# A change to a kernel

A Trainium2 kernel in Tile. Each change is traced through the code before it is run; then its result is given, and at the end why.

## The inputs

From the reference program:

~~~python
D_MODEL = 1024
BATCH = 1
SEQ = 2048
DEPTH = 1
GRID_W = 64
CTX_LEN = 256
HG_DIM = 128
HG_WIDTH = D_MODEL // 2
HG_HEADS = HG_WIDTH // HG_DIM
MLP_WIDTH = D_MODEL - HG_WIDTH
MLP_HEADS = 4
MLP_DIM = MLP_WIDTH // MLP_HEADS
MLP_CHUNK = 128
SCAN_CHUNK = 32
MIX_WIDTH = HG_WIDTH + MLP_WIDTH
PROJ_WIDTH = 5 * HG_WIDTH + 2 * MLP_WIDTH
D_FF = 2816
CONV_W = 3
EPS = 1e-6
kernel_name = "hybrid_hgrn2_gmlp_dit_prefix"
_drawn_inputs = setup_inputs
def setup_inputs(seed: int = 0) -> dict:
    key = jax.random.key(seed)
    ks = jax.random.split(key, 22)
    nrm = jax.random.normal
    L, D, F = DEPTH, D_MODEL, D_FF
    return {
        "x": nrm(ks[0], (BATCH, SEQ, D), jnp.float32),
        "c": nrm(ks[1], (BATCH, D), jnp.float32),
        "ctx": nrm(ks[2], (BATCH, CTX_LEN, D), jnp.float32),
        "c_ctx": nrm(ks[3], (D,), jnp.float32),
        "w_ada": nrm(ks[4], (L, D, 6 * D), jnp.float32) * (0.5 * D ** -0.5),
        "b_ada": nrm(ks[5], (L, 6 * D), jnp.float32) * 0.02,
        "norm_mix": 1.0 + 0.1 * nrm(ks[6], (L, D), jnp.float32),
        "norm_ffn": 1.0 + 0.1 * nrm(ks[7], (L, D), jnp.float32),
        "w_in": nrm(ks[8], (L, D, PROJ_WIDTH), jnp.float32) * D ** -0.5,
        "lb_logits_fwd": nrm(ks[9], (L, HG_WIDTH), jnp.float32),
        "lb_logits_bwd": nrm(ks[10], (L, HG_WIDTH), jnp.float32),
        "hg_norm": 1.0 + 0.1 * nrm(ks[11], (L, HG_WIDTH), jnp.float32),
        "sgu_norm_g": 1.0 + 0.1 * nrm(ks[12], (L, MLP_WIDTH), jnp.float32),
        "sgu_norm_b": 0.02 * nrm(ks[13], (L, MLP_WIDTH), jnp.float32),
        "w_spatial": nrm(ks[14], (L, MLP_HEADS, MLP_CHUNK, MLP_CHUNK), jnp.float32) * MLP_CHUNK ** -0.5,
        "b_spatial": 1.0 + 0.1 * nrm(ks[15], (L, MLP_HEADS, MLP_CHUNK), jnp.float32),
        "w_out": nrm(ks[16], (L, MIX_WIDTH, D), jnp.float32) * MIX_WIDTH ** -0.5,
        "w_up": nrm(ks[17], (L, D, 2 * F), jnp.float32) * D ** -0.5,
        "conv_w": nrm(ks[18], (L, CONV_W, CONV_W, F), jnp.float32) / CONV_W,
        "conv_b": 0.02 * nrm(ks[19], (L, F), jnp.float32),
        "w_down": nrm(ks[20], (L, F, D), jnp.float32) * F ** -0.5,
        "norm_final": 1.0 + 0.1 * nrm(ks[21], (D,), jnp.float32),
    }
def setup_inputs(seed=0):
    import zlib
    import numpy as np
    out = dict(_drawn_inputs(seed))
    spreads = {}
    factors = {'ctx': 200.0,
     'c_ctx': 123.725,
     'hg_norm': 3.737,
     'sgu_norm_g': 3.804,
     'sgu_norm_b': 25.181,
     'b_spatial': 3.641,
     'conv_b': 8.0}
    for name, (base, spread) in spreads.items():
        noise = np.random.default_rng([zlib.crc32(name.encode()), seed]).standard_normal(out[name].shape)
        drawn = base * np.exp(spread * noise) if base else spread * noise
        out[name] = __import__('jax').numpy.asarray(drawn.astype(out[name].dtype))
    for name, factor in factors.items():
        out[name] = (out[name] * factor).astype(out[name].dtype)
    return out
~~~

## The kernel

This version passes the check below. Parts that the changes do not touch are left out, as marked.

~~~python
from contextlib import ExitStack, nullcontext
import numpy as np
import concourse.bass as bass
from concourse import mybir
from concourse.masks import make_identity
from concourse._compat import with_exitstack
F32 = mybir.dt.float32
F32R = mybir.dt.float32r
BF16 = mybir.dt.bfloat16
U8 = mybir.dt.uint8
AF = mybir.ActivationFunctionType
ALU = mybir.AluOpType
PSUM = bass.MemoryType.PSUM
DRAM = bass.MemoryType.DRAM
P = 128
D = 1024
NK = D // P
SEQ = 2048
TH = SEQ // 2
NCH = TH // P
# ... lines 21 to 23 left out
FF = 2816
NF = FF // P
# ... lines 26 to 29 left out
AL = 512
def level_masks():
    i = np.arange(P)
    m = []
    for b in LV:
        same = (i[:, None] // (2 * b)) == (i[None, :] // (2 * b))
        opp = (i[:, None] // b) != (i[None, :] // b)
        m.append(same & opp)
    m.append(np.eye(P, dtype=bool))
    return np.ascontiguousarray(np.stack(m, 1).reshape(P, 8 * P).astype(np.float32))
def view(t, off, dims):
    return bass.AP(t.tensor, t.offset + off, [list(t.ap[0])] + [list(d) for d in dims])
# ... lines 42 to 53 left out
class Kept:
    def __init__(self, engine, pin):
        self.engine, self.pin = engine, pin
    def __getattr__(self, name):
        f = getattr(self.engine, name)
        return lambda *a, **kw: self.pin(f(*a, **kw))
@with_exitstack
def tile_trunk(ctx, tc, x, c, cx, c_ctx, w_ada, b_ada, norm_mix, norm_ffn, w_in, hg_norm, sgu_g, sgu_b,
               w_sp, b_sp, w_out, w_up, conv_w, conv_b, w_down, norm_final, masks, out):
    nc = tc.nc
    V, S, G, T = nc.vector, nc.scalar, nc.gpsimd, Tensor(nc.tensor)
    ld = nc.sync.dma_start
    st = nc.sync.dma_start
    pin = tc.keep_in_program_order
    x = x[0]
    w_ada, w_in, w_out, w_up, w_down = w_ada[0], w_in[0], w_out[0], w_up[0], w_down[0]
    cst = ctx.enter_context(tc.tile_pool(name="cst", bufs=1))
    dr = ctx.enter_context(tc.tile_pool(name="dr", bufs=1, space=DRAM))
# ... lines 72 to 74 left out
    G.memset(ones, 1.0)
    vec = cst.tile([P, 50], F32, name="vec")
    taps = cst.tile([P, 9 * NF], F32, name="taps")
    mhalf = cst.tile([P, 8], F32, name="mhalf")
    G.memset(mhalf, -0.5)
    nmix, nffn, hgn, sgg, sgb, cvb = (vec[:, 0:8], vec[:, 8:16], vec[:, 16:20], vec[:, 20:24], vec[:, 24:28], vec[:, 28:50])
    a1 = cst.tile([P, 2, 8], F32, name="a1")
    s1 = cst.tile([P, 2, 8], F32, name="s1")
    a2 = cst.tile([P, 8], F32, name="a2")
    s2 = cst.tile([P, 8], F32, name="s2")
    cs2 = cst.tile([P, 8, 2], F32, name="cs2")
    g_d = dr.tile([2, D], F32, name="g_d")
    oT_d = [dr.tile([P, NK, TH], F32, name=f"oT{hh}") for hh in range(2)]
# ... lines 88 to 94 stand in the diff
        keep(G.tensor_scalar(out=r[:, :n], in0=ss, scalar1=scale, scalar2=bias, op0=ALU.mult, op1=ALU.add))
        r2 = pool.tile([P, 8], F32, tag="rs2", name="rs2") if out is None else out
        G.tensor_tensor(out=r2[:, :n], in0=r[:, :n], in1=mhalf[:, :n], op=ALU.pow)
        return r2
    def split(hi, lo, raw, eng=None, keep=lambda i: i):
        keep(S.copy(hi, raw))
        (eng or G).tensor_sub(lo, raw, hi.bitcast(F32))
    def mm3(ps, lhi, llo, rhi, rlo, first, last):
# ... lines 103 to 105 left out
    class Pump:
        def __init__(self):
            self.tasks, self.soon, self.at = [], [], 0.0
        def add(self, g):
            self.tasks.append(g)
        def later(self, fn, wait):
            self.soon.append((T.t + wait, fn))
        def step(self):
            while self.tasks:
                try:
                    wait = next(self.tasks[0])
                except StopIteration:
                    self.tasks.pop(0)
# ... lines 119 to 136 left out
    hg_q, bg_q = Pump(), Pump()
    def slot():
        hg_q.slot()
        bg_q.slot()
    es1, esh, esk, esw = ExitStack(), ExitStack(), ExitStack(), ExitStack()
    with es1:
        ps = es1.enter_context(tc.tile_pool(name="ps1", bufs=1, space=PSUM, reuse_waits="tile"))
        p1 = es1.enter_context(tc.tile_pool(name="p1", bufs=1, reuse_waits="tile"))
        pm = es1.enter_context(tc.tile_pool(name="pm", bufs=1, reuse_waits="tile"))
        pk = esk.enter_context(tc.tile_pool(name="pk", bufs=1, side="right", reuse_waits="tile"))
        ph = esh.enter_context(tc.tile_pool(name="ph", bufs=1, side="right", reuse_waits="tile"))
        wa = [p1.tile([P, NK, TH], F32, tag=t, name="wa", align_bytes=AL) for t in ("xl", "xh")]
        wsT = pm.tile([P, NH, P], F32, name="wsT")
        rh = pm.tile([P, NH, P], F32, name="rh")
        msk = pm.tile([P, 8, P], U8, name="msk")
        hf = [pm.tile([P, P], F32, name=f"hf{h}") for h in range(NH)]
        hb = [pm.tile([P, P], F32, name=f"hb{h}") for h in range(NH)]
        tb0 = [pm.tile([P, NCH], F32, name=f"tb0_{h}") for h in range(NH)]
        def bank(tag):
            return ps.tile([P, 512], F32, tag=tag, name=tag, bufs={"pj": 3, "sc": 2, "mi": 3}[tag])
        def raw_tile():
            return p1.tile([P, D], F32, tag="raw", name="raw", bufs=3)
        w_raw, w_free = {}, [0, 1]
        def load_raw(key):
            raw = raw_tile().rearrange("p (k c) -> p k c", c=P)
            ld(raw, w_in[:, key[0]:key[0] + P].rearrange("(k p) c -> p k c", p=P))
            w_raw[key] = raw
        def split_w(key):
            if key not in w_raw:
                load_raw(key)
            raw, at = w_raw.pop(key), w_free.pop(0)
            hi = p1.tile([P, NK, P], F32R, tag=f"whi{at}", name="whi", align_bytes=AL)
            lo = p1.tile([P, NK, P], F32R, tag=f"wlo{at}", name="wlo", align_bytes=AL)
            split(hi, lo, raw, V)
            return hi, lo, at
        def x_sums():
            return pm.tile([P, 8], F32, tag="xss", name="xss", bufs=2)
        def x_square(xs, ss, i0=0, keep=pin):
            for i, xt in enumerate(xs):
                jk = pm.tile([P, D], BF16, tag="acc", name="xjk")
                keep(S.activation(jk, xt, AF.Square, accum_out=ss[:, i0 + i:i0 + i + 1]))
        def x_scale(xs, ss, keep=pin):
            r = rstd(pm, ss[:, :len(xs)], len(xs), 1.0 / D, keep=keep)
            for i, xt in enumerate(xs):
                keep(V.tensor_scalar(out=xt, in0=xt, scalar1=r[:, i:i + 1], scalar2=None, op0=ALU.mult))
        def x_mod(pt, which, k, hi, lo, n, eng):
            fl = pm.tile([P, 512], F32, tag="sig", name="xfl", bufs=2)
            V.tensor_scalar(out=fl[:, :n], in0=pt, scalar1=a1[:, which, k:k + 1], scalar2=s1[:, which, k:k + 1],
                            op0=ALU.mult, op1=ALU.add)
# ... lines 186 to 188 left out
        cc = pm.tile([P, 2, 8], F32, name="cc")
        ld(cc[:, 0, :], c[0].rearrange("(p k) -> p k", k=8))
        ld(cc[:, 1, :], c_ctx.rearrange("(p k) -> p k", k=8))
        sg = pm.tile([P, 2, 8], F32, name="sg")
# ... lines 193 to 195 left out
        xc = [raw_tile() for i in range(2)]
        acc = ph.tile([P, 2, 512], F32, tag="qs", name="acc")
        G.memset(acc, 0.0)
        def load_ada(g, qs=(0, 1)):
            for q in (qs,) if isinstance(qs, int) else qs:
                t = wa[g // 2][:, 4 * (g % 2) + 2 * q:4 * (g % 2) + 2 * q + 2, :]
                wts[g, q] = t.rearrange("p a (b e) -> p (a b) e", e=512)
                ld(wts[g, q], wv[:, 4 * q:4 * q + 4, g * 512:(g + 1) * 512])
        bc = pm.tile([P, 16], F32, name="bc")
# ... lines 205 to 209 left out
        def ada_rows(g, tag):
            rows[g] = pm.tile([2, 512], F32, tag=tag, name="rows", bufs=2)
            S.copy(rows[g], pa.pop(g)[:2, :])
# ... lines 213 to 217 left out
        def ada_sums(w, k0, k1):
            for k in range(k0, k1):
                V.scalar_tensor_tensor(out=acc[:, w, :], in0=wts[1, k // 4][:, k % 4, :], scalar=cs2[:, k, w:w + 1],
                                       in1=acc[:, w, :], op0=ALU.mult, op1=ALU.add)
        def ada_ones(w, to, o):
            for j in range(4):
                T.matmul(to[:, o + 2 * j:o + 2 * j + 2], acc[:, w, j * P:(j + 1) * P], ones[:, :2], start=True, stop=True)
            put_ada(1, to[:, o:o + 8].rearrange("p (j u) -> p u j", u=2)[:, :1, :], w, w + 1)
        def put_ada(g, cols, w0, w1):
            sl = slice(4 * (g % 2), 4 * (g % 2) + 4)
            dst = (s1, a1)[g // 2][:, w0:w1, sl]
            V.tensor_add(dst, cols, view(bc, 4 * g, [[0, w1 - w0], [1, 4]]))
            if g > 1:
                V.tensor_mul(dst, dst, view(vec, sl.start, [[0, w1 - w0], [1, 4]]))
        chl = pk.tile([P, NK, CTX], F32R, tag="F", name="ch", align_bytes=AL)
        cll = ph.tile([P, NK, CTX], F32R, tag="Q", name="cl", align_bytes=AL)
        def ctx_mod(k):
            pt = pct[k // 2][:, (k % 2) * 256:(k % 2) * 256 + 256]
            sc, sh = a1[:, 1, k:k + 1], s1[:, 1, k:k + 1]
            fl = pm.tile([P, 512], F32, tag="sig", name="xfl", bufs=2)
            if k < 4:
                S.activation(fl[:, :CTX], pt, AF.Identity, bias=sh, scale=sc)
                S.copy(chl[:, k, :], fl[:, :CTX])
            else:
                S.activation(chl[:, k, :], pt, AF.Identity, bias=sh, scale=sc)
                V.tensor_scalar(out=fl[:, :CTX], in0=pt, scalar1=sc, scalar2=sh, op0=ALU.mult, op1=ALU.add)
# ... lines 244 to 250 left out
        xg = [ph.tile([P, D], F32, tag=t, name="xg", bufs=2) for t in ("vt", "vt", "sgt", "sgt")]
        x_rows = [x[i * P:(i + 1) * P, :] for i in range(2 * NCH)]
# ... lines 253 to 452 left out
            def f(n0, n, pj):
                S.activation(F[:, d_t, n0:n0 + n], pj, AF.Sigmoid)
                S.activation(K[:, d_k, n0:n0 + n], pj, AF.Sigmoid, scale=-1.0)
            return f
        def sink_gate_x(F, K, d_t, d_k):
            def f(n0, n, pj):
                S.activation(F[:, d_t, n0:n0 + n], pj, AF.Sigmoid)
                if d_k == 0:
                    o = view(K, n0, [[TH + 1, 2], [2, n // 2]])
                else:
                    o = view(K, n0 + TH, [[1 - TH, 2], [2, n // 2]])
                S.activation(o, pj.rearrange("p (m h) -> p h m", h=2), AF.Sigmoid, scale=-1.0)
# ... lines 465 to 486 left out
            def f(n0, n, pj):
                vc = pm.tile([P, 512], F32, tag="vv", name="vv", bufs=2)
                S.copy(vc[:, :n], pj)
                def g():
                    pt = bank("mi")
                    for i in range(n // P):
                        T.transpose(pt[:, i * P:(i + 1) * P], vc[:, i * P:(i + 1) * P], ident)
                    S.copy(vt[:, n0:n0 + n], pt[:, :n])
                hg_q.later(g, 2.2)
            return f
        def ctx_state(h, F, K, vt):
# ... lines 498 to 507 left out
            kt = ph.tile([P, 512], F32, tag="on", name="ckt", bufs=2)
            S.copy(kt, pt)
            yield 2.0
            pd = bank("mi")
# ... lines 512 to 529 left out
        cS = ph.tile([P, 4, CTX], F32, tag="S", name="cS")
# ... lines 531 to 617 left out
            return ph.tile([P, 512], F32, tag="on", name="on", bufs=2)
# ... lines 619 to 645 left out
        def hg(hh, h, F, K, qs, vt, sgt):
# ... lines 647 to 652 left out
            sc = ph.tile([P, NCH, P], F32, tag="S", name="sc")
            for g in range(0, NCH, 4):
# ... lines 655 to 658 left out
                S.copy(sc[:, g:g + 4, :], pb.rearrange("p (c t) -> p c t", t=P))
            done.add((hh, h, "diag"))
            yield 3.6
            tot = F
            for l, B in enumerate(LV):
# ... lines 664 to 668 left out
                for g in range(0, NCH, 4):
                    pb = bank("sc")
                    for i in range(4):
                        off = (g + i) * P
                        o = pb[:, i * P:(i + 1) * P]
                        if B < 4:
                            o = view(pb, i * P, [[B, 2], [2 * B, P // (2 * B)], [1, B]])
                        T.matmul(o, K[:, 0, off:off + P], view(Q, off, dims), start=True, stop=True)
                    V.copy_predicated(sc[:, g:g + 4, :], view(msk, l * P, [[0, 4], [1, P]]),
# ... lines 678 to 685 left out
            for d in range(2):
                for g in range(0, TH, 512):
# ... lines 688 to 691 left out
                    S.copy(kt[:, d, g:g + 512], pt)
            if (hh, h) == (1, NH - 1):
                wo_early("K")
            done.add((hh, h, "keys"))
            yield 2.5
            gates_done()
            fs = ph.tile([P, NCH + 1, P], F32, tag="fs", name="fs")
            bs_ = ph.tile([P, NCH + 1, P], F32, tag="bst", name="bs_")
            for d, dst, o in ((0, fs, 1), (1, bs_, 0)):
                for g in range(0, NCH, 4):
                    pd = bank("mi")
                    for i in range(4):
                        sl = slice((g + i) * P, (g + i + 1) * P)
                        T.matmul(pd[:, i * P:(i + 1) * P], kt[:, d, sl], vt[:, sl], start=True, stop=True)
                    S.copy(dst[:, o + g:o + g + 4, :], pd.rearrange("p (c t) -> p c t", t=P))
# ... lines 707 to 712 left out
            else:
                S.copy(tb0[h], tot[:, 0, :])
                st(dh_d[h], bs_[:, :NCH, :].rearrange("p c t -> p (c t)"))
                st(qb_d[h], Q[:, 0, :])
                st(sg_d[h], sgt)
            yield 7.0 if hh == 1 else 4.0
            on = []
            for g in range(0, NCH, 4):
                po = bank("mi")
                for i in range(4):
                    ch = g + i
                    sl = slice(ch * P, (ch + 1) * P)
# ... lines 725 to 729 left out
                if hh == 1:
                    if g == 0:
                        gates_done()
                    on.append(o_tile())
                    S.copy(on[-1], po)
                    on[-1] = on[-1], o_norm(on[-1])
                else:
                    ot = pm.tile([P, 512], F32, tag="ot", name="op", bufs=2)
                    S.copy(ot, po)
                    st(op_d[h][:, g * P:g * P + 512], ot)
# ... lines 740 to 743 left out
        def wo_load(t):
            ld(t.bitcast(F32), wo_d[:, len(wo)])
            wo.append(t)
        def wo_early(tag):
            wo_load(pk.tile([P, 2, D], F32R, tag=tag, name="wo", bufs=2 if tag == "K" else 1, align_bytes=AL))
        def deferred(h):
            Qb = ph.tile([P, 2, TH], F32, tag="Q", name="Qb", align_bytes=AL)[:, 0, :]
            sgt = ph.tile([P, NCH + 1, P], F32, tag="fs", name="sgb")[:, :NCH, :].rearrange("p c t -> p (c t)")
            op = ph.tile([P, TH], F32, tag="S", name="op")
            bs_ = ph.tile([P, NCH + 1, P], F32, tag="bst", name="bs2")
            ld(bs_[:, :NCH, :], dh_d[h].rearrange("p (c t) -> p c t", t=P))
            ld(Qb, qb_d[h])
            ld(op, op_d[h])
            ld(sgt, sg_d[h])
# ... lines 758 to 761 left out
            for g in range(0, NCH, 4):
# ... lines 763 to 766 left out
                sl = slice(g * P, g * P + 512)
                if g == 0:
                    gates_done()
                on.append(o_tile())
# ... lines 771 to 775 left out
        def ada_block(e):
            col = 2 * D + e * 512
            acc = pm.tile([P, 512], F32, tag="acc", name="acc")
            G.memset(acc, 0.0)
            ld(acc[0:1, :], b_ada[0:1, col:col + 512])
            for k in range(0, 8, 2):
                wt = raw_tile().rearrange("p (k c) -> p k c", k=2)
                ld(wt, w_ada[:, col:col + 512].rearrange("(p k) e -> p k e", k=8)[:, k:k + 2, :])
                for i in range(2):
                    V.scalar_tensor_tensor(out=acc, in0=wt[:, i, :], scalar=cs2[:, k + i, 0:1], in1=acc,
                                           op0=ALU.mult, op1=ALU.add)
# ... lines 787 to 790 left out
            if e in (0, 1, 6, 7):
                T.matmul(pa[:1, :], ones[:, :1], acc, start=True, stop=True)
                gr = pm.tile([P, 512], F32, tag="ot", name="gr", bufs=2)
                S.copy(gr[:1, :], pa[:1, :])
                st(g_d[e // 6:e // 6 + 1, hf_ * 512:hf_ * 512 + 512], gr[:1, :])
            else:
                for j in range(4):
                    T.matmul(pa[:, 2 * j:2 * j + 2], acc[:, j * P:(j + 1) * P], ones[:, :2], start=True, stop=True)
                if e in (2, 3):
                    V.tensor_copy(s2[:, hf_ * 4:hf_ * 4 + 4], pa[:, 0:8:2])
                else:
                    V.scalar_tensor_tensor(out=a2[:, hf_ * 4:hf_ * 4 + 4], in0=pa[:, 0:8:2], scalar=1.0,
                                           in1=nffn[:, hf_ * 4:hf_ * 4 + 4], op0=ALU.add, op1=ALU.mult)
            yield 0.0
        def w_out_ops():
            for k in range(NK):
                for n in range(2):
                    cl = slice(n * 512, n * 512 + 512)
                    raw = raw_tile()
                    w, g = raw[:, :512], raw[:, 512:]
                    ld(w, w_out[k * P:(k + 1) * P, cl])
                    ld(g, g_d[0:1, cl].broadcast_to([P, 512]))
                    yield 5.0
                    hi = pm.tile([P, 512], F32, tag="acc", name="wo_hi")
                    V.tensor_mul(w, w, g)
                    split(hi.bitcast(F32R), g.bitcast(F32R), w, V)
# ... lines 817 to 834 stand in the diff
                S.activation(t, pj, AF.Sigmoid)
                V.scalar_tensor_tensor(out=dst[:, n0:n0 + n], in0=pj, scalar=scale, in1=t, op0=ALU.mult, op1=ALU.mult)
            return f
        def head(hh, h):
            prev = (hh, h - 1) if h else (hh - 1, NH - 1)
            before = (hh, h - 2) if h > 1 else (hh - 1, NH - 2 + h)
            t = {}
            def pre_v():
# ... lines 843 to 850 left out
                    need(hg_q, (prev[0], prev[1], "diag"))
                t["qs"] = ph.tile([P, TH], F32, tag="qs", name="qs")
            def pre_g():
                if prev[0] >= 0:
                    need(hg_q, (prev[0], prev[1], "keys"))
                else:
                    need(bg_q, "x1")
                    for e in range(8):
# ... lines 859 to 865 stand in the diff
                hg_q.add(marked(hg(hh, h, t["F"], t["K"], t["qs"], t["vt"], t["sgt"]), (hh, h, "end")))
                if hh == 1:
                    hg_q.add(deferred(h))
            front = tile_banks(4 * HW + h * P, lambda: silu(t["sgt"], 1.0), TH, pre_v)
            front += tile_banks(2 * HW + h * P, lambda: sink_v(t["vt"]))
            front += tile_banks(3 * HW + h * P, lambda: silu(t["qs"], float(P) ** -0.5), TH, pre_q)
            ff = tile_banks(0 * HW + h * P, lambda: sink_gate_x(t["F"], t["K"], 1, 0), TH, pre_g)
            fb = tile_banks(1 * HW + h * P, lambda: sink_gate_x(t["F"], t["K"], 0, 1))
            return front, [ff[0], fb[0], ff[1], fb[1]], post
        def sgu_banks(hh, h):
            t = {}
            def pre():
                need(bg_q, "misc")
# ... lines 879 to 889 left out
        xa = [(front[0][0], 0, 512, front[0][3], lambda p=front[0][4]: (need(bg_q, "x0a"), p())),
              (front[1][0], 512, 512, front[1][3], lambda: need(bg_q, "x0b"))]
        parts = {"c": ctx_banks, "g": xa, "v": front[2:4], "q": front[4:6], "s": sgu_banks(0, 0), "t": sgu_banks(0, 1)}
        seq = []
        for item in "c c c c c c g c g v c v q c q s c s s c s t c t t t".split():
            seq.append(parts[item].pop(0))
# ... lines 896 to 903 left out
        for item in "f1 v2 b1 f2 u2 b2 f3 v3 u3 b3".split():
# ... lines 905 to 908 left out
            elif item[0] == "b":
# ... lines 910 to 915 left out
        for q in range(0, TH, 512):
            for k in range(0, NK, 2):
                ld(xh[:, k:k + 2, q:q + 512].bitcast(F32), xh_d[:, k:k + 2, q:q + 512])
                ld(xl[:, k:k + 2, q:q + 512].bitcast(F32), xl_d[:, k:k + 2, q:q + 512])
# ... lines 920 to 930 left out
        def open_wo():
            hg_q.drain()
            gates_done()
            bg_q.drain()
            esh.close()
            pw = esw.enter_context(tc.tile_pool(name="pw", bufs=1, side="right", reuse_waits="tile"))
            first_o.append(lambda: pw.tile([P, 2, NK, P], F32R, tag="o", name="o", align_bytes=AL))
            early = len(wo)
            def load():
                raw = raw_tile().rearrange("p (k c) -> p k c", c=P)
                ld(raw, oT_d[0][:, :, 0:P])
                for k in range(early, NK):
                    wo.append(pw.tile([P, 2, D], F32R, name=f"wo{k}", align_bytes=AL))
                for n in range(2):
                    sl = slice(n * 512, n * 512 + 512)
                    for k in range(early, NK):
                        ld(wo[k][:, :, sl].bitcast(F32), wo_d[:, k, :, sl])
                yield 17.0
                o = first_o[0]()
                split(o[:, 0], o[:, 1], raw, V, pin)
                first_o.append(o)
                yield 0.0
            bg_q.add(load())
# ... lines 954 to 962 left out
        bg_q.drain()
# ... lines 964 to 981 left out
    def raw_tile2(j):
        return px.tile([P, 4, 2 * P], F32, tag=f"raw{j}", name="raw")
    class Unit:
        def __init__(self, hh, kind, p, slots):
            self.slots = slots
            self.hh, self.kind, self.f = hh, kind, 2 * p
            self.raw, self.A, self.s2 = [], {}, None
        def load_half(self, k):
            col = self.f * P + (FF if self.kind == "g" else 0)
            raw = raw_tile2(self.slots[k])
            ld(raw, w_up[k * 512:(k + 1) * 512, col:col + 2 * P].rearrange("(k p) c -> p k c", p=P))
            self.raw.append(raw)
# ... lines 994 to 996 left out
        def prep(self, i):
            a11, a21 = self.raw[0][:, :, :P], self.raw[0][:, :, P:]
            a12, a22 = (self.raw[1][:, :, :P], self.raw[1][:, :, P:]) if i else (None, None)
# ... lines 1000 to 1005 left out
            if i == 0:
                G.tensor_sub(a21, a11, a21)
            elif i == 1:
                pin(G.tensor_sub(self.s2, a22, a21))
            elif i == 2:
                G.tensor_add(a11, self.s2, a11)
            elif i == 3:
                G.tensor_sub(a12, a12, self.s2)
    units = []
    for hh in range(2):
        order = [("g", 0), ("g", 1)]
        for p in range(2, NF // 2):
            order += [("g", p), ("a", p - 2)]
        order += [("a", NF // 2 - 2), ("a", NF // 2 - 1)]
# ... lines 1020 to 1023 left out
        at = first[n] if n < 2 else [14 * (n // 2) + 2 * i + 3 * (n % 2) for i in range(7)]
# ... lines 1025 to 1039 left out
    with tc.tile_pool(name="po", bufs=1, reuse_waits="tile") as po:
        def second_norm(hh, g0, xs, ss, bank_, first, step):
# ... lines 1042 to 1045 left out
            cl = slice(g0 // 2 * P, g0 // 2 * P + P)
# ... lines 1047 to 1073 left out
        tiles = [(0, g) for g in range(NCH)] + [(1, g) for g in range(NCH)]
        nt_ = len(tiles)
        def fetch_o(t):
            hh, g = tiles[t]
            raw = raw_tile2(2 * (t % 2 == 0)).rearrange("p a b -> p (a b)").rearrange("p (k c) -> p k c", c=P)
# ... lines 1079 to 1084 left out
        def fetch_x(t):
            xt = raw_tile2(2 if t == nt_ - 1 else 1 + 2 * (t % 2))
# ... lines 1087 to 1089 left out
        xts = {0: fetch_x(0)}
        ops = {0: first_o[1]}
        xs = []
        for t, (hh, g) in enumerate(tiles):
# ... lines 1094 to 1104 left out
            pd = dbank()
            o = ops.pop(t)
            for n in range(2):
                for k in range(NK):
                    mm3(pd[:, n, :], o[:, 0, k, :], o[:, 1, k, :], wo[k][:, 0, n * 512:(n + 1) * 512],
                        wo[k][:, 1, n * 512:(n + 1) * 512], k == 0, k == NK - 1)
                    if t + 1 < nt_ or n == 0 and k < 4:
                        bg_q.slot()
# ... lines 1113 to 1115 left out
            xn = v_tile()[:, :D]
            V.tensor_add(xn, pd.rearrange("p a b -> p (a b)"), xts.pop(t))
            st(xn_d[t], xn)
            S.activation(pd.rearrange("p a b -> p (a b)"), xn, AF.Square, accum_out=ss[:, g % 2:g % 2 + 1])
            if t + 1 == nt_:
                units[1].load_half(1)
            xs.append(xn)
            if g % 2:
                how = (ubank, 6.0, 3.0) if t + 1 < nt_ else (lambda: dbank()[:, 0, :], 9.0, 4.5)
                norm = second_norm(hh, g - 1, xs, ss, *how)
                if t + 1 < nt_:
                    bg_q.drain()
                wait = next(norm)
                bg_q.drain()
                bg_q.add(norm)
                bg_q.at = T.t + wait
# ... lines 1132 to 1134 left out
    gs_d = [dr.tile([P, 2, GW], F32, name=f"gs{f}") for f in range(NF)]
    as_d = [dr.tile([P, GW], F32, name=f"as{f}") for f in range(NF)]
    m_d = [dr.tile([P, SEQ], F32, name=f"m{f}") for f in range(NF)]
# ... lines 1138 to 1143 left out
    def load_b(hh, i, w):
        ld(B[i][w].bitcast(F32), yd[hh][:, w, i])
# ... lines 1146 to 1149 left out
    for i in range(4):
        V.memset(view(gp[i], 0, [[(RH + 1) * RW, 2], [1, RW]]), 0.0)
        V.memset(view(gp[i], 0, [[RW, RH + 2], [RW - 1, 2]]), 0.0)
    def g_rows(hh, f, n2):
        return view(gp[f % 4], (1 + 2 * n2) * RW + 1, [[4 * RW, 4], [RW, 2], [1, GW]])
    def v_cols(hh, f, n2):
        return view(vals[hh, f], hh * GW + n2 * P, [[2 * P, 4], [1, P]])
# ... lines 1157 to 1159 left out
    def edge(hh, f):
        e = edges[:, f % 4]
        if hh:
            ld(e[:, 0, :], gs_d[f][:, 1, :])
            ld(e[:, 1, :], as_d[f])
        return e
    def conv(hh, f, e):
# ... lines 1167 to 1171 left out
        for t in range(1, 9):
            V.scalar_tensor_tensor(out=cr, in0=gt[:, t // 3:t // 3 + RH, t % 3:t % 3 + GW],
                                   scalar=taps[:, t * NF + f:t * NF + f + 1], in1=cr, op0=ALU.mult, op1=ALU.add)
            yield
        if hh:
            for t in range(6, 9):
                V.scalar_tensor_tensor(out=e[:, 0, :], in0=gt[:, 1, t % 3:t % 3 + GW],
                                       scalar=taps[:, t * NF + f:t * NF + f + 1], in1=e[:, 0, :],
                                       op0=ALU.mult, op1=ALU.add)
        tapped.add((hh, f))
# ... lines 1182 to 1185 left out
        if hh == 0:
            pin(S.activation(vt[:, :TH - GW], cp[:, :TH - GW], AF.Gelu))
            S.copy(e[:, 0, :], cp[:, TH - GW:])
            S.dma_start(gs_d[f][:, 1, :], e[:, 0, :])
            pin(G.memset(vt[:, TH - GW:TH], 1.0))
        else:
            pin(S.activation(vt[:, GW:], cp, AF.Gelu))
            S.activation(e[:, 0, :], e[:, 0, :], AF.Gelu)
            pin(G.tensor_mul(vt[:, :GW], e[:, 0, :], e[:, 1, :]))
# ... lines 1195 to 1208 left out
    def need(which, key):
        while key not in which:
            if not conv_step():
                while stores:
                    stores.pop(0)[1]()
                back.pop(0)
                out_v[0] -= 1
    def put_m(hh, f):
        vt = vals[hh, f]
        def store():
            if hh == 0:
                pin(st(m_d[f][:, :TH - GW], vt[:, :TH - GW]))
                st(as_d[f], vt[:, TH - GW:TH])
            else:
                pin(st(m_d[f][:, TH - GW:], vt))
        stores.append((now[0] + 3, store))
        back.append(now[0] + 6)
    def quad(p, kind):
        return p.rearrange("p (j c) -> p j c", c=P) if kind == "a" else p.rearrange("p (j r c) -> p j r c", r=2, c=GW)
    def after(u, i, p):
        hh, f, kind = u.hh, u.f, u.kind
        if i == 0:
            t = pf.tile([P, 2 * 512], F32, tag="keep", name="keep", bufs=2)
            u.u, u.u3 = t[:, :512], t[:, 512:]
            S.copy(u.u, p)
# ... lines 1234 to 1240 left out
        c, n2, add = {1: (0, 0, u.u), 4: (1, 1, u.u3), 5: (0, 1, u.u3), 6: (1, 0, u.u)}[i]
        if kind == "g":
            if f >= 4:
                need(tapped, (hh, f + c - 4))
            V.tensor_add(g_rows(hh, f + c, n2), quad(p, kind), quad(add, kind))
        else:
            need(vals, (hh, f + c))
            o = v_cols(hh, f + c, n2)
            if i < 5:
                if i == 4:
                    V.tensor_add(u.u, p, u.u)
                V.tensor_add(p, p, add)
                V.tensor_mul(o, quad(p, kind), o)
            else:
                V.tensor_add(add, p, add)
                G.tensor_mul(o, quad(add, kind), o)
# ... lines 1257 to 1259 left out
        if kind == "g" and i == 6:
            for ff in (f, f + 1):
                if hh == 0:
                    st(gs_d[ff][:, 0, :], gp[ff % 4][:, RH, 1:GW + 1])
                else:
                    ld(gp[ff % 4][:, 0, 1:GW + 1], gs_d[ff][:, 0, :])
                work.append(conv(hh, ff, edge(hh, ff)))
    NJ = NF // 2
# ... lines 1268 to 1274 stand in the diff
        split(*bt, b, V)
        ops[n] = *at, *bt
    def down(pd, n, i, first, last):
        mh, ml, wh, wl = ops[n]
        sl = slice(i * P, (i + 1) * P)
        mm3(pd, mh[:, sl], ml[:, sl], wh, wl, first, last)
    now = [0]
# ... lines 1282 to 1288 left out
    for n, (u, i) in enumerate(((2, 4), (2, 6), (1, 4))):
        def load(n=n):
            t = raw_tile2((3, 0, 1)[n]).rearrange("p a b -> p (a b)")
            ld(t, a_src(0, 0, n))
# ... lines 1293 to 1295 left out
    for n, (u, i) in enumerate(prods):
        now[0] = n
        while stores and (stores[0][0] <= n):
            stores.pop(0)[1]()
        while back and back[0] <= n:
            back.pop(0)
# ... lines 1302 to 1304 left out
        for k in range(4):
            mm3(p, hi[:, k, :], lo[:, k, :], B[i][0][:, k, :], B[i][1][:, k, :], k == 0, k == 3)
            bg_q.slot()
        if n == 11:
            bg_q.drain()
# ... lines 1310 to 1319 left out
        if n == NP - 8:
            ts = [c_tile().rearrange("p a b -> p (a b)").bitcast(F32) for i in range(2)]
            wr = [ts[j // 2][:, j % 2 * 512:j % 2 * 512 + 512] for j in range(3)]
            for j in range(3):
                ld(wr[j], b_src(0, 0, j))
# ... lines 1325 to 1332 left out
    while stores:
        stores.pop(0)[1]()
    esp.close()
    ps3 = ctx.enter_context(tc.tile_pool(name="ps3", bufs=1, space=PSUM, reuse_waits="tile"))
    V = Kept(nc.vector, pin)
    def banks():
        return [ps3.tile([P, 512], F32, tag="dn", name="dn", bufs=8) for i in range(NCH)]
    pds = banks()
    for n in range(3):
        for i in range(NCH):
            down(pds[i], n, i, n == 0, False)
    esx.close()
    pd_ = ctx.enter_context(tc.tile_pool(name="pd", bufs=1, reuse_waits="tile"))
    sT = pb.tile([P, NR * 4 * 512], F32, tag="xah", name="sT", align_bytes=AL)
    sS = pd_.tile([P, NJ, TH], F32, tag="sS", name="sS", align_bytes=AL)
    thl = pd_.tile([P, 3, 2, 512], F32R, name="thl", align_bytes=AL)
# ... lines 1349 to 1354 stand in the diff
        return pd_.tile([P, TH], F32, tag="mr", name="mr", bufs=4)
    def wr():
        nw[0] += 1
        o = NJ * 512 + (nw[0] - 1) % 5 * 512
        return sT[:, o:o + 512]
    def sTj(j):
        return sT[:, j * 512:(j + 1) * 512]
    def get(t, src):
        pin(ld(t, src))
        return t
    def load(n):
        q, j = divmod(n, NJ)
        if q == 0:
            ra[n] = get(mr(), a_src(0, 0, j)), get(sTj(j), b_src(0, 0, j))
            get(sS[:, j, :], a_src(1, 1, j))
        elif q == 1:
            ra[n] = get(mr(), a_src(0, 1, j)), get(wr(), b_src(1, 0, j))
            rb[n] = get(mr(), a_src(1, 0, j)), get(wr(), b_src(0, 1, j))
        elif q == 2:
            ra[n] = sS[:, j, :], sTj(j)
            rb[n] = get(mr(), a_src(0, 0, j)), get(wr(), b_src(1, 1, j))
        elif q == 3:
            ra[n] = sS[:, j, :], sTj(j)
            rb[n] = get(mr(), a_src(0, 1, j)), None
        elif q == 4:
            ra[n] = get(mr(), a_src(0, 0, j)), get(wr(), b_src(1, 1, j))
            rb[n] = get(mr(), a_src(1, 0, j)), get(wr(), b_src(0, 1, j))
        elif q == 5:
            ra[n] = sS[:, j, :], get(wr(), b_src(1, 1, j))
            rb[n] = None, get(wr(), b_src(1, 0, j))
        elif q == 6:
            ra[n] = get(mr(), a_src(1, 1, j)), sTj(j)
# ... lines 1387 to 1394 left out
            o = 8 * TH + (j - NJ + 4) * TH
            return tail[:, o:o + 512], tail[:, o + 512:o + 1024]
        return thl[:, n % 3, 0, :], thl[:, n % 3, 1, :]
    def prepare(n):
        if n >= 7 * NJ:
            return
        q, j = divmod(n, NJ)
        (a, b), (a2_, b2) = ra.pop(n), rb.pop(n, (None, None))
        if q == 4:
            V.tensor_sub(a, a, a2_)
            V.tensor_sub(b, b, b2)
        cast(n, a, b, slot_s(n), slot_t(n))
        S_, T_ = sS[:, j, :], sTj(j)
        if q == 1:
            V.tensor_add(S_, a2_, S_)
            V.tensor_sub(T_, b2, T_)
        elif q == 2:
            V.tensor_sub(S_, S_, a2_)
            V.tensor_sub(T_, b2, T_)
        elif q == 3:
# ... lines 1415 to 1420 stand in the diff
    def flat(t):
        return t.rearrange("p a b -> p (a b)")
    def root(ss, plus=D * EPS):
        a, r = (pd_.tile([P, 1], F32, tag=t, name=t, bufs=4) for t in ("ra", "rr"))
        G.tensor_scalar(out=a, in0=ss, scalar1=plus, scalar2=None, op0=ALU.add)
        G.tensor_tensor(out=r, in0=a, in1=mhalf[:, :1], op=ALU.pow)
        return r
    def row_out(ti, t, r):
        V.scalar_tensor_tensor(out=t, in0=t, scalar=r[:, 0:1], in1=nf, op0=ALU.mult, op1=ALU.mult)
        st(out[ti * P:(ti + 1) * P, :], t)
    xts, odd_ss = {}, {}
    def odd_rows(i):
        o = odd[i]
        V.tensor_add(flat(o), flat(o), xts.pop(i))
        odd_ss[i] = pd_.tile([P, 2], F32, name=f"oss{i}")
        square(o[:, 1, :], odd_ss[i][:, 1:2])
        V.tensor_scalar(out=odd_ss[i][:, 1:2], in0=odd_ss[i][:, 1:2], scalar1=D * EPS, scalar2=None, op0=ALU.add)
        if i == NCH - 1:
            V.tensor_mul(o[:, 1, :], o[:, 1, :], nf[:, 512:])
    roots = {}
    def odd_sum(i, pd):
        o, ss = odd[i], odd_ss[i]
        V.tensor_sub(o[:, 0, :], o[:, 0, :], pd)
        pin(S.activation(pd, o[:, 0, :], AF.Square, accum_out=ss[:, 0:1]))
        roots[i] = root(ss[:, 0:1], ss[:, 1:2])
    def odd_out(i):
        o, r = odd[i], roots[i]
        if i < NCH - 1:
            row_out(NCH + i, flat(o), r)
            return
        V.scalar_tensor_tensor(out=o[:, 0, :], in0=o[:, 0, :], scalar=r[:, 0:1], in1=nf[:, :512],
                               op0=ALU.mult, op1=ALU.mult)
        S.mul(o[:, 1, :], o[:, 1, :], r[:, 0:1])
        for n in (1, 0):
            st(out[(NCH + i) * P:(NCH + i + 1) * P, n * 512:n * 512 + 512], o[:, n, :])
    side = []
    def sums_behind(q, i):
        o, e = odd[i], even[i]
# ... lines 1459 to 1471 stand in the diff
            side.append(f)
# ... lines 1473 to 1479 stand in the diff
            side.append(f)
    def evict(q, i, pd):
# ... lines 1482 to 1489 stand in the diff
    for n in range(3, 6):
        load(n)
    for j in range(3):
        get(sTj(j), b_src(0, 0, j))
        get(sS[:, j, :], a_src(1, 1, j))
    prepare(3)
    prepare(4)
    NB = 4
    for n in range(3, 7 * NJ - NB):
# ... lines 1499 to 1506 stand in the diff
        if n == 6 * NJ:
            tail = pd_.tile([P, NJ * TH], F32R, tag="sS", name="tail", align_bytes=AL)
            tail_s = tail[:, :8 * TH].rearrange("p (s w c) -> p s w c", s=4, w=2)
        if q < 6:
            load(n + 3)
            prepare(n + 2)
        else:
# ... lines 1514 to 1517 left out
        for i in range(NCH):
# ... lines 1519 to 1521 left out
        for _ in range(1 + (q == 6)):
            if side and j < NJ - 1:
                side.pop(0)()
    assert not side
    for i in range(NCH):
# ... lines 1527 to 1531 left out
    odd_out(NCH - 1)
_INS = ["x", "c", "ctx", "c_ctx", "w_ada", "b_ada", "norm_mix", "norm_ffn", "w_in", "hg_norm", "sgu_norm_g", "sgu_norm_b",
        "w_spatial", "b_spatial", "w_out", "w_up", "conv_w", "conv_b", "w_down", "norm_final"]
def kernel(**inputs):
# ... lines 1536 to 1542 left out
    out = nc.dram_tensor("out_0_dram", (1, SEQ, D), F32, kind="ExternalOutput").ap()
# ... lines 1544 to 1547 left out
~~~

## The check

Each version is built for the chip and then run in the instruction-level simulator with its race detector on. The run must end, and the outputs must be finite and agree with the reference within bounds. A version can fail by a data race, a semaphore race, a deadlock, NaN or inf, wrong values, a read of memory that it has not written, or a refusal by the build. The simulator fills memory that was never written with NaN and refuses most reads of bytes that still belong to an earlier tile. Tile gives a tile its slot at its first write; tiles of one tag take their slots in the order in which the code first writes them, while other ready work may be reordered; a deadlock over slots is found when the kernel is built.

## Change 1, to the kernel above

~~~diff
--- before.py
+++ after.py
@@ -88,7 +88,6 @@
     xh_d = dr.tile([P, NK, TH], F32, name="xh_d")
     xl_d = dr.tile([P, NK, TH], F32, name="xl_d")
     wo_d = dr.tile([P, NK, 2, D], F32, name="wo_d")
-    wd_d = [dr.tile([P, 2, D], F32, name=f"wd{j}") for j in range(NF // 2)]
     xn_d = [dr.tile([P, D], F32, name=f"xn{i}") for i in range(2 * NCH)]
     def rstd(pool, ss, n, scale, bias=EPS, keep=lambda i: i, out=None):
         r = pool.tile([P, 8], F32, tag="rs", name="rs")
@@ -817,18 +816,6 @@
                     st(wo_d[:, k, 0, cl], hi)
                     st(wo_d[:, k, 1, cl], g)
                     yield 2.5
-        def w_down_ops():
-            for n in range(2):
-                cl = slice(n * 512, n * 512 + 512)
-                g = pm.tile([P, 512], F32, tag="acc", name="g2")
-                ld(g, g_d[1:2, cl].broadcast_to([P, 512]))
-                for j in range(NF // 2):
-                    raw = raw_tile().rearrange("p (a c) -> p a c", a=2)
-                    ld(raw, w_down[2 * j * P:2 * (j + 1) * P, cl].rearrange("(a p) c -> p a c", p=P))
-                    yield 9.0
-                    pin(V.tensor_mul(raw, raw, view(g, 0, [[0, 2], [1, 512]])))
-                    st(wd_d[j][:, :, cl], raw)
-                    yield 2.5
         def silu(dst, scale):
             def f(n0, n, pj):
                 t = pm.tile([P, 512], F32, tag="sig", name="sig", bufs=2)
@@ -859,7 +846,6 @@
                         bg_q.add(ada_block(e))
                     bg_q.add(w_out_ops())
                     bg_q.add(conv_taps())
-                    bg_q.add(w_down_ops())
                 t["F"] = pk.tile([P, 2, TH], F32, tag="F", name="F", align_bytes=AL)
                 t["K"] = pk.tile([P, 2, TH], F32, tag="K", name="K", bufs=2, align_bytes=AL)
             def post():
@@ -1268,7 +1254,7 @@
     def a_src(r, c, j):
         return m_d[2 * j + c][:, r * TH:(r + 1) * TH]
     def b_src(c, n, j):
-        return wd_d[j][:, c, n * 512:(n + 1) * 512]
+        return w_down[(2 * j + c) * P:(2 * j + c + 1) * P, n * 512:(n + 1) * 512]
     ops = {}
     def cast(n, a, b, at, bt):
         split(*at, a, V)
@@ -1349,6 +1335,8 @@
     odd = [pd_.tile([P, 2, 512], F32, name=f"odd{i}") for i in range(NCH)]
     even = [pd_.tile([P, 2, 512], F32, name=f"even{i}") for i in range(NCH)]
     nf = pd_.tile([P, D], F32, name="nf")
+    g2 = pd_.tile([P, D], F32, name="g2")
+    ld(g2, g_d[1:2, :].broadcast_to([P, D]))
     nw = [0]
     ra, rb = {}, {}
     def mr():
@@ -1415,6 +1403,7 @@
             V.tensor_sub(S_, a2_, S_)
         elif q == 5:
             V.tensor_sub(T_, T_, b2)
+            G.tensor_mul(T_, T_, g2[:, :512])
     def square(t, ss):
         jk = pd_.tile([P, D], BF16, tag="jk", name="jk")
         S.activation(jk[:, :t.shape[-1]], t, AF.Square, accum_out=ss)
@@ -1459,13 +1448,11 @@
         if q == 1:
             side.append(lambda: V.tensor_add(e[:, 0, :], e[:, 0, :], o[:, 0, :]))
         elif q == 3:
-            def f():
-                V.tensor_add(e[:, 1, :], e[:, 1, :], o[:, 0, :])
-                V.tensor_add(e[:, 1, :], e[:, 1, :], o[:, 1, :])
-            side.append(f)
+            side.append(lambda: V.tensor_add(e[:, 1, :], o[:, 0, :], o[:, 1, :]))
         elif q == 4:
             def f():
                 V.tensor_add(o[:, 1, :], o[:, 1, :], o[:, 0, :])
+                G.tensor_mul(flat(o), flat(o), g2)
                 xts[i] = get(mr(), xn_d[NCH + i])
                 if i > 1:
                     odd_rows(i - 2)
@@ -1473,7 +1460,10 @@
             if i == NCH - 1:
                 side.extend([lambda: odd_rows(i - 1), lambda: odd_rows(i)])
         elif q == 5:
+            G.tensor_mul(flat(e), flat(e), g2)
+            xt = get(mr(), xn_d[i])
             def f():
+                V.tensor_add(flat(e), flat(e), xt)
                 ss = pd_.tile([P, 2], F32, tag="ss", name="ss", bufs=4)
                 square(flat(e), ss[:, 0:1])
                 row_out(i, flat(e), root(ss[:, 0:1]))
@@ -1482,8 +1472,10 @@
         o, e = odd[i], even[i]
         if q in (0, 2):
             S.copy(o[:, q // 2, :], pd)
-        elif q in (1, 5):
-            V.tensor_add(e[:, q // 5, :], pd, e[:, q // 5, :])
+        elif q == 1:
+            S.copy(e[:, 0, :], pd)
+        elif q == 5:
+            V.tensor_add(e[:, 1, :], pd, e[:, 1, :])
         elif q in (3, 4):
             V.tensor_add(o[:, 0, :], pd, o[:, 0, :])
         sums_behind(q, i)
@@ -1499,8 +1491,6 @@
         q, j = divmod(n, NJ)
         if j == 0:
             pds = banks()
-        if n in range(4, 4 + NCH):
-            ld(flat(even[n - 4]), xn_d[n - 4])
         if n == 2 * NJ - 3:
             ld(nf, norm_final.rearrange("(o d) -> o d", o=1).broadcast_to([P, D]))
             S.mul(nf, nf, float(D) ** 0.5)
~~~

### Trace

1. Hunks in order.
 - h1: DRAM tiles `wd_d` removed.
 - h2: `w_down_ops` removed (tags "acc" and "raw", reads of `g_d[1:2]`, stores to `wd_d`).
 - h3: its `bg_q.add` removed.
 - h4: `b_src` now slices `w_down` directly, [128, 512].
 - h5: new `g2` [P, 1024] F32 in `pd_`, loaded by broadcast from `g_d[1:2]`.
 - h6: at q == 5, `T_` is multiplied by `g2[:, :512]` on GpSimd.
 - h7: the q == 3 side task becomes a single write of `e[:, 1, :]`. The q == 4 task adds a GpSimd multiply of `o`.
 - h8: the q == 5 branch adds a multiply of `e`, `xt = get(mr(), xn_d[i])` outside `f`, and an add inside `f`.
 - h9: `evict` at q == 1 copies, and at q == 5 adds only into half 1.
 - h10: the loads of `xn_d` into `even` are removed.

2. h1 to h4. Does anything still read `wd_d`? The only printed reader was `b_src`, and it now gives `w_down[(2*j+c)*P:(2*j+c+1)*P, n*512:(n+1)*512]`. The old store put rows `(a p)` of block pair j at `[:, a, cl]`, so c selects the same 128 rows. For j = 10, c = 1 the rows are 2688 to 2815, the last of 2816. Shape and dtype match `sTj(j)` and `wr()`. The removed generator set no `done` key in its own lines, and queue drains stay valid with fewer tasks. This closes.

3. h5. Who writes `g_d` row 1? `ada_block(e)` for e = 6, 7 stores `g_d[e // 6:e // 6 + 1, ...]`, columns 0 to 511 and 512 to 1023. These remain queued in `pre_g` and lie earlier in the code than the load. DRAM tiles are tracked, so the load follows both stores. The growth is 4096 bytes per partition. Printed `pd_` members include `sS` 45056, `thl` 12288, `odd` 32768, `even` 32768, `nf` 4096, `g2` 4096, `mr` 16384 and `jk` 2048, but the sizes of `pb` and the other open pools are partly left out, so no total can be formed. A space refusal stays a small open chance.

4. h6, the arithmetic. Is each product scaled exactly once? Products 0 to 5 now use raw weights. T goes b00, then b01 - b00 at q 1, b11 - b01 + b00 at q 2, and minus b10 at q 5, where the column gate is applied. At q 6 `ra[n] = get(mr(), a_src(1, 1, j)), sTj(j)` uses that T, and `odd_sum` subtracts its product from `o[:, 0, :]`, columns 0 to 511, so `g2[:, :512]` is the right half. The multiply follows the subtraction and precedes the cast in `prepare(6*NJ + j)`, with tracked dependencies. Both operands are in SBUF, which GpSimd may use.

5. h7 and h9. `o` half 0 holds P0, half 1 holds P2, and half 0 gains P3 and P4. Eviction at q 1 writes e0 = P1, and the side task adds o0 = P0. The q 3 task writes e1 = o0 + o1, the first write of that half. The q 4 task forms o1 += o0 and then scales both halves, before `odd_rows` adds x.
 Are these tasks done in time? One side task runs per n while `j < NJ - 1`, i.e. ten per q. Eight tasks from q 1 run in q 2, eight from q 3 run in q 4, and ten from q 4 (eight plus two) run in q 5. So `e` and `o` are complete at the q 5 eviction. The lambdas bind names local to `sums_behind`. `S.copy` from PSUM to SBUF is legal.

6. h8, values. At q 5, e1 += P5, then e *= g2, then x is added in `f` before `square`. Removing the old x loads is matched by this add. The values are right if the code can run.

7. h8, slots. `mr()` returns tag "mr" with bufs=4. The old x loads went straight into `even` and used none of these slots. The new line stands outside `f`, so all eight loads xt0 to xt7 are written when q 5 is evicted, while each reader `V.tensor_add(flat(e), flat(e), xt)` waits in `side`. The eviction call itself is in a left-out line. It lies in the `for i in range(NCH)` part of an iteration, with `pds` replaced at the next j == 0, so the eight belong to n = 6*NJ - 1 = 65.

8. Running it by hand. At q 5, loads use `sS` and `wr()`, with no mr tile. `load(n + 3)` at n = 63, 64, 65 writes A0, A1, A2 for products 66, 67, 68. `prepare(n + 2)` at n = 64 and 65 reads A0 and A1. A2 is still unread at the eviction.
 The order of first writes in the tag is therefore A0, A1, A2, xt0, ..., xt7, A3. Before xt0, the q 4 tasks' x tiles are freed through `odd_rows(7)` at n = 64.
 - xt0 takes the fourth slot.
 - xt1 and xt2 take those of A0 and A1.
 - xt3 needs A2 freed by `prepare(68)`.
 - xt4 needs xt0 freed, xt5 needs xt1, xt6 needs xt2, xt7 needs xt3.
 - A3 needs xt4 freed, that is, side task f4 issued.

9. Can Vector reach f4 before it needs A3? At q == 6 two side tasks run per n: f0, f1 at n = 66, f2, f3 at n = 67, f4, f5 at n = 68. A3 is product 69's operand, cast by `prepare(69)`. The pace of two ahead puts `prepare(69)` at n = 67, before f2. The q == 6 branch (lines 1514 to 1517) is left out. The main loop ends at n = 72 and leaves four products to the last loop, so products 68 to 76 must be prepared within about seven iterations, which needs at least the same pace.

10. Could the scheduler move f2, f3 and f4 ahead of `prepare(69)`? `V = Kept(nc.vector, pin)` pins every Vector instruction of this phase in program order, and `get` pins its loads. The cast's `split(*at, a, V)` subtraction is on that pinned engine, so it may not be passed. The circle is: `prepare(69)` on Vector waits for the load of A3; that load waits for the slot of xt4; xt4 is read by f4's add; f4's add stands after `prepare(69)` on Vector. More directly, xt6 needs f2, also behind `prepare(69)`, and A3's first write cannot go before xt6 within the tag.

11. Does the old pattern contradict this? In the q 4 tasks the load is inside `f`, `odd_rows(i - 2)` frees it two tasks later, and at most three are live while q 5 uses no mr tile. That fits four slots. The new code writes all eight loads before any of their readers, so the two differ.

12. Remaining places. `nf`, `root` and `row_out` are unchanged. GpSimd's multiplies on `o` and `e` read data written by Vector or ScalarE, so they are ordered as tracked dependencies. No new PSUM access is shared, since `S.copy` and `V.tensor_add` on `pd` are tracked reads.

13. Weighing. The arithmetic, the `g_d` source and the operand legality hold. The eight pinned `mr` loads over four slots, written before their pinned readers, form a cycle that the build should find over slots. The remaining doubt is the hidden q == 6 branch and the unformed space total. The forecast is a deadlock.

Verdict before the run: it deadlocks (chance of passing: 6 in 100).

### Result

The version deadlocked.

~~~text
DeadlockException: Deadlock detected!
Tile mr_19446 (needed by I-19447, InstDMACopy from kernel.py::1351) is waiting for a slot of tag 'mr' (without tag= or offset=, a tile's tag is its name) of pool 'pd' (bufs=4); all of that tag's slots are held by mr_19418, mr_19425, mr_19432, mr_19439.
If the tiles on a line above must be live at the same time, raise bufs= for their tag or give some of them another tag.
  line 1534, in kernel: with _tile.TileContext(nc) as tc:
~~~

## Trying a fix

Steps 7 to 10 found this fault. The DMA at line 1351 is `get`. The four holders and the waiting `mr_19446` are numbered seven apart, so they are likely five successive x tiles. The repair here is to finish each x tile before the next needs its slot.

~~~diff
--- before.py
+++ after.py
@@ -1449,5 +1449,10 @@
             side.append(lambda: V.tensor_add(e[:, 0, :], e[:, 0, :], o[:, 0, :]))
         elif q == 3:
-            side.append(lambda: V.tensor_add(e[:, 1, :], o[:, 0, :], o[:, 1, :]))
+            def f():
+                V.tensor_add(e[:, 1, :], o[:, 0, :], o[:, 1, :])
+                G.tensor_mul(flat(e), flat(e), g2)
+                xt = get(mr(), xn_d[i])
+                V.tensor_add(flat(e), flat(e), xt)
+            side.append(f)
         elif q == 4:
             def f():
@@ -1461,8 +1466,5 @@
                 side.extend([lambda: odd_rows(i - 1), lambda: odd_rows(i)])
         elif q == 5:
-            G.tensor_mul(flat(e), flat(e), g2)
-            xt = get(mr(), xn_d[i])
             def f():
-                V.tensor_add(flat(e), flat(e), xt)
                 ss = pd_.tile([P, 2], F32, tag="ss", name="ss", bufs=4)
                 square(flat(e), ss[:, 0:1])
@@ -1476,4 +1478,5 @@
             S.copy(e[:, 0, :], pd)
         elif q == 5:
+            V.tensor_mul(pd, pd, g2[:, 512:])
             V.tensor_add(e[:, 1, :], pd, e[:, 1, :])
         elif q in (3, 4):
~~~

The x tiles now live only inside the q 3 tasks, which run during q 4. There `load(n + 3)` leaves two `mr` tiles after `prepare(n + 2)`, so x makes three, and it is read at once. Half 0 is complete by then; half 1 lacks only the q 5 product, which is gated in PSUM before its add. No tile grows. What remains is a later fault that the deadlock hid, such as values. Chance of passing: 86 in 100.

The patched version passed the check.

The pass confirms that the circle over `mr` is gone and that gating half 1 in two parts gives right values. It does not tell which x tiles held the slots, and it was not run on a chip. The patch cures the fault. The gate and the raw `w_down` reads stay; given up are the late x add and the single gating of `even`, since eight q 5 evictions gain a multiply in PSUM.

## Why change 1 failed

The rule that decides the case is that a tile with a reader still to come keeps its slot, so while four such tiles hold the slots of a tag with `bufs=4`, a fifth one waits for a reader that is able to run. It comes from the slot order given under "The check", `bufs=4` and the message. Before the change the x loads for the `even` rows went straight into `even` and took no `mr` slot.

On a chip. The build stops while the instructions are being ordered, so no program exists and nothing reaches a chip.

On a chip. The build stops while the instructions are being ordered, so no program exists and nothing reaches a chip.

The trace in hindsight. Step 7 found the eight loads ahead of their readers, and steps 8 to 10 turned this into a circle over slots. Steps 4 and 5 hold as well: the patched version keeps the gate on T and the sums of the products, and its values are right.

Step 9's place of `prepare(69)` at n = 67 is inferred from left-out lines, and step 10 takes the effect of `pin` from its name. The even numbering fits a stop at xt4 or later with A2 already freed, but does not single out xt6. Step 11's words that q 5 uses no `mr` tile are too wide: its products use none, but its iterations n = 63 to 65 load A0, A1 and A2, as step 8 says. The old pattern still fits four slots. The patched version has the same `g2` and passed, so the space total that step 3 left open fits.

To carry over. When a load is moved into a per-tile eviction while its reader goes to a deferred queue, count the tiles of that tag that are written and not yet released before the first reader runs against `bufs`. Include the next operands that share the tag and the pinned work standing ahead of the readers.
